# A change to a kernel

A Trainium2 kernel in Tile. Each change is traced through the code before it is run; then its result is given, and at the end why.

## The inputs

From the reference program:

~~~python
D_MODEL = 1024
BATCH = 1
SEQ = 512
DEPTH = 1
CHUNK = 64
Q_BLOCK = 128
EPS = 1e-6
D_FF = 2816
N_MOD = 9
GDN_HEADS = 4
GDN_DK = 128
GDN_DV = 128
CONV_K = 4
MLA_HEADS = 4
MLA_NOPE = 128
MLA_ROPE = 64
MLA_V = 128
MLA_Q_LORA = 384
MLA_KV_LORA = 256
ROPE_BASE = 10000.0
GDN_WIDTH = GDN_HEADS * GDN_DV
MLA_WIDTH = MLA_HEADS * MLA_V
MIX_WIDTH = GDN_WIDTH + MLA_WIDTH
IN_SPLITS = (GDN_HEADS * GDN_DK,
             GDN_HEADS * GDN_DK,
             GDN_WIDTH,
             GDN_WIDTH,
             GDN_HEADS,
             GDN_HEADS,
             MLA_Q_LORA,
             MLA_KV_LORA,
             MLA_ROPE)
N_IN = sum(IN_SPLITS)
IN_OFFSETS = tuple(int(o) for o in np.cumsum(IN_SPLITS)[:-1])
kernel_name = "hybrid_gdn_mla_macaron_adaln_block"
~~~

The reference program's inputs, by name, type and shape:

~~~text
x: float32 [1, 512, 1024]
c: float32 [1, 1024]
positions: int32 [1, 512]
w_ada: float32 [1, 1024, 9216]
b_ada: float32 [1, 9216]
ffn1_w_in: float32 [1, 1024, 5632]
ffn1_w_out: float32 [1, 2816, 1024]
w_in: float32 [1, 1024, 2760]
gdn_conv_w: float32 [1, 4, 1536]
gdn_a_log: float32 [1, 4]
gdn_dt_bias: float32 [1, 4]
gdn_norm_w: float32 [1, 128]
mla_q_norm_w: float32 [1, 384]
mla_w_uq: float32 [1, 384, 768]
mla_kv_norm_w: float32 [1, 256]
mla_w_ukv: float32 [1, 256, 1024]
qkn_q_nope: float32 [1, 128]
qkn_q_rope: float32 [1, 64]
qkn_k_nope: float32 [1, 128]
qkn_k_rope: float32 [1, 64]
mla_out_norm_w: float32 [1, 128]
w_out: float32 [1, 1024, 1024]
ffn2_w_in: float32 [1, 1024, 5632]
ffn2_w_out: float32 [1, 2816, 1024]
~~~

## The kernel

This version passes the check below. Parts that the changes do not touch are left out, as marked.

~~~python
import math
from contextlib import contextmanager
import numpy as np
import concourse.bass as bass
import concourse.tile as tile
from concourse import mybir
from concourse.masks import make_identity
from concourse._compat import with_exitstack
F32 = mybir.dt.float32
F32R = mybir.dt.float32r
I32 = mybir.dt.int32
AF = mybir.ActivationFunctionType
ALU = mybir.AluOpType
AX = mybir.AxisListType
P = 128
NT = 512
D = 1024
KT = D // P
NB = NT // P
DFF = 2816
FT = DFF // P
EPS = 1e-6
HALF = NT // 2
KPARTS = ((0, 8), (8, 8), (16, 6))
PLAIN = 4
STEPS = {0: "up0", 1: "up1", 3: "s2", 4: "s3", 6: "s1", 9: "s4", 12: "gate1"}
def drain(*gens):
    gens = list(gens)
    while gens:
        for g in list(gens):
            if next(g, "end") == "end":
                gens.remove(g)
class Side:
    def __init__(self, wide=1):
        self.todo, self.open, self.wide, self.at = [], [], wide, 0
    def add(self, *gens):
        self.todo.extend(gens)
    def step(self, n=1):
        for _ in range(n):
            while len(self.open) < self.wide and self.todo:
                self.open.append(self.todo.pop(0))
            if not self.open:
                return
            self.at %= len(self.open)
            if next(self.open[self.at], "end") == "end":
                self.open.pop(self.at)
            else:
                self.at += 1
    def flush(self):
        while self.open or self.todo:
            self.step()
class Rates:
    def __init__(self, sides, rates):
        self.sides, self.rates, self.at = sides, rates, 0
    def step(self, n=1):
        self.at += n
        for side, r in zip(self.sides, self.rates):
            side.step(int(self.at * r + .01) - int((self.at - n) * r + .01))
class Block:
    def __init__(self, ctx, tc, ins, out):
        self.ctx, self.tc, self.nc, self.ins, self.out = ctx, tc, tc.nc, ins, out
        self.cp = ctx.enter_context(tc.tile_pool(name="cp", bufs=1))
        self.sp = ctx.enter_context(tc.tile_pool(name="sp", bufs=4))
        self.wp = ctx.enter_context(tc.tile_pool(name="wp", bufs=4))
        self.slots = ctx.enter_context(tc.tile_pool(name="slots", bufs=56))
        self.late = None
        self.psa = ctx.enter_context(tc.tile_pool(name="psa", bufs=3, space=bass.MemoryType.PSUM))
        self.psb = ctx.enter_context(tc.tile_pool(name="psb", bufs=5, space=bass.MemoryType.PSUM))
# ... lines 69 to 72 left out
    def name(self, s):
        self.n += 1
        return f"{s}{self.n}"
    def slot(self, dt=F32, s="s", late=False):
        pool = self.slots if not (late and self.late) else self.late
        return pool.tile([P, NT], dt, tag="slot", name=self.name(s))
    def const(self, shape, dt=F32, s="c"):
        n = self.name(s)
        return self.cp.tile(shape, dt, tag=n, name=n)
    def small(self, w, s="m", bufs=4):
        return self.sp.tile([P, w], F32, tag=f"{s}{w}", name=self.name(s), bufs=bufs)
    def acc(self):
        return self.psa.tile([P, NT], F32, tag="a", name=self.name("pa"))
    def aux(self):
        return self.psb.tile([P, NT], F32, tag="b", name=self.name("pb"))
    def load(self, dst, src):
        return self.nc.sync.dma_start(dst, src)
    @contextmanager
    def traced(self):
        every = self.nc.cur_bb.bb.instructions
        last, found = every[-1], []
        yield found
        found += every[next(k for k in reversed(range(len(every))) if every[k] is last) + 1:]
    def follow(self, ins, name):
        self.tc.add_manual_dep(ins, name, mybir.DependencyInfo(
            mybir.DependencyClass.NoSync, mybir.DependencyReason.DATA), reason="issue order")
    @contextmanager
    def in_order(self):
        with self.traced() as block:
            yield
        self.ends = {}
        for i in block:
            if i.engine in self.ends:
                self.follow(i, self.ends[i.engine])
            self.ends[i.engine] = i.name
    @contextmanager
    def matmuls_in_order(self, after=None):
        self.loose = set()
        with self.traced() as block:
            yield
        for i in block:
            if i.engine == mybir.EngineType.PE and i.name not in self.loose:
                if after:
                    self.follow(i, after)
                after = i.name
        self.last_mm = after
    @contextmanager
    def behind(self):
        ends = self.ends
        with self.traced() as block:
            yield
        for i in block:
            if i.engine in ends:
                self.follow(i, ends[i.engine])
    def table(self, *args, **kw):
        ins = self.nc.scalar.activation(*args, **kw).ins
        if self.tabled:
            self.follow(ins, self.tabled)
        self.tabled = ins.name
# ... lines 132 to 147 left out
    def split_w(self, raw, hi, lo):
        self.nc.scalar.copy(hi, raw)
        self.nc.vector.tensor_tensor(out=lo, in0=raw, in1=hi.bitcast(F32), op=ALU.subtract)
    def w_tiles(self):
        t = lambda dt, tag: self.wp.tile([P, 8, P], dt, tag=tag, name=self.name(tag))
        return t(F32, "wr"), t(F32R, "wh"), t(F32R, "wl")
    def unit(self, src, kts=8):
        raw, hi, lo = self.w_tiles()
        self.load(raw[:, :kts, :], src.rearrange("(k p) f -> p k f", p=P))
        self.split_w(raw[:, :kts, :], hi[:, :kts, :], lo[:, :kts, :])
        return hi, lo
    def unit_wide(self, src):
        raw, hi, lo = self.w_tiles()
        self.load(raw.rearrange("p (k e) f -> p k (e f)", k=4), src.rearrange("(k p) f -> p k f", p=P))
        self.split_w(raw, hi, lo)
        half = lambda w, e: w.rearrange("p (k e) f -> p k e f", k=4)[:, :, e, :]
        return [(half(hi, e), half(lo, e)) for e in range(2)]
    def unit_krab(self):
        w = self.ins["w_in"][0]
        raw, hi, lo = self.w_tiles()
        self.nc.gpsimd.memset(raw[:, :, 72:], 0.0)
        self.load(raw[:, :, 0:64], w[:, 2696:2760].rearrange("(k p) f -> p k f", p=P))
        self.load(raw[:, :, 64:72], w[:, 2048:2056].rearrange("(k p) f -> p k f", p=P))
        self.split_w(raw, hi, lo)
        return hi, lo
# ... lines 173 to 175 left out
        def up(w1, f0, f1):
            for f in range(f0, f1):
                cols(w1, f * P)
                cols(w1, DFF + f * P)
# ... lines 180 to 195 left out
    def prefetch(self, n):
        while len(self.ready) < n and self.specs:
            self.ready.append(self.specs.pop(0)())
    def next_unit(self, ahead=1):
        self.prefetch(1 + ahead)
        return self.ready.pop(0)
    def mm3(self, out, wh, wl, xh, xl, start, stop):
        mm = self.nc.tensor.matmul
        mm(out, wh, xh, start=start, stop=False)
        mm(out, wh, xl, start=False, stop=False)
        mm(out, wl, xh, start=False, stop=stop)
    def dense(self, p, unit, xs, ts=slice(0, NT), k0=0, k1=KT, last=KT - 1, off=0):
        hi, lo = unit
        for k in range(k0, k1):
            xh, xl = xs[k + off]
            self.mm3(p[:, ts], hi[:, k, :], lo[:, k, :], xh[:, ts], xl[:, ts], k + off == 0, k + off == last)
# ... lines 212 to 242 left out
        def raw(b, j):
            pt = self.aux()
            for t in range(4):
                nc.tensor.transpose(pt[:, t * P:(t + 1) * P], self.xtok[b][j][:, t * P:(t + 1) * P], self.ident)
            nc.vector.tensor_copy(xall[:, 4 * j:4 * j + 4, b * P:(b + 1) * P], pt.rearrange("p (t c) -> p t c", t=4))
        tiles = [(b, j) for b in range(NB) for j in range(2)]
# ... lines 249 to 259 left out
        def columns(kt, sg, pg):
            k = slice(kt, kt + 1)
            for m in range(2):
                nc.tensor.matmul(pg[:, 256 + m:257 + m], sg[:, m * P:m * P + P], self.sel4, start=True, stop=True)
            nc.vector.tensor_tensor(out=self.c1[:, k], in0=pg[:, 256:257], in1=self.vT[:, k], op=ALU.add)
            nc.vector.scalar_tensor_tensor(out=self.c2[:, k], in0=pg[:, 257:258], scalar=1.0, in1=self.vT[:, 8 + kt:9 + kt],
                                           op0=ALU.add, op1=ALU.add)
        def weights(kt):
            raw, hi, lo = loads[kt][1]
            self.split_w(raw[:, :6, :], hi[:, :6, :], lo[:, :6, :])
            return hi, lo
# ... lines 271 to 317 left out
    def phase0_load(self, kt):
        a1, win = self.ins["w_ada"][0], self.ins["ffn1_w_in"][0]
        a = self.p0.tile([P, KT, 2, P], F32, tag="ar", name=self.name("ar"))
        w = self.w_tiles()
        def ada():
            for m in range(2):
                self.load(a[:, :, m, :], a1[:, m * D + kt * P:m * D + (kt + 1) * P].rearrange("(k p) n -> p k n", p=P))
        ada()
        self.loaded = self.load(w[0][:, :6, :].rearrange("p (m j) f -> p m (j f)", m=2),
                  win[kt * P:(kt + 1) * P, :].rearrange("p (m f) -> p m f", m=2)[:, :, :384])
        return a, w
    def phase0_cols(self, kt, a):
        nc = self.nc
        pg = self.aux()
        for q in range(4):
            for e in range(2):
                kc = 2 * q + e
                nc.tensor.matmul(pg[32 * q:32 * q + 32, :256], self.sc[:, kc:kc + 1].to_broadcast([P, 32]),
                                 a[:, kc], start=(e == 0), stop=(e == 1), tile_position=(0, 32 * q))
        sg = self.slot(s="sg")[:, :256]
        nc.scalar.copy(sg, pg[:, :256])
        return sg, pg
    def new_h(self):
        self.h = [(self.slot(F32R, "hh"), self.slot(F32R, "hl")) for _ in range(KT)]
    def rstd_diag(self, v):
        return self.diag(self.rms_cols(v, v.shape[1], D))
    def diag(self, r):
        nc = self.nc
        n = r.shape[1]
        dg = self.slot(s="dg")
        for i in range(n):
            nc.vector.tensor_scalar(out=dg[:, i * P:(i + 1) * P], in0=self.ident, scalar1=r[:, i:i + 1], scalar2=None,
                                    op0=ALU.mult)
        return dg
    def spread_diag(self, dg, n):
        nc = self.nc
        pr = self.aux()
        nc.tensor.matmul(pr[:, :n * P], self.ones, dg[:, :n * P], start=True, stop=True)
        rb = self.slot(s="rb")
        nc.scalar.copy(rb[:, :n * P], pr[:, :n * P])
        return rb
# ... lines 359 to 361 left out
        def low(kt, t):
            hh, hl = self.h[kt]
            nc.vector.scalar_tensor_tensor(out=hl[:, ts], in0=t, scalar=shift[:, kt:kt + 1],
                                           in1=hh[:, ts].bitcast(F32), op0=ALU.add, op1=ALU.subtract)
# ... lines 366 to 375 left out
    def square_in(self, t, ts, acc):
        nc = self.nc
        w = ts.stop - ts.start
        if t == 0:
            nc.scalar.activation(acc[:, ts], self.xT[t][:, ts], AF.Square)
            return
        sq = self.slot(s="sq")
        nc.scalar.activation(sq[:, :w], self.xT[t][:, ts], AF.Square)
        eng = nc.gpsimd if w < NT and ts.start == 0 else nc.vector
        eng.tensor_tensor(out=acc[:, ts], in0=acc[:, ts], in1=sq[:, :w], op=ALU.add)
    def norm_half(self, half, acc, j, keep=False):
        ts = slice(half * HALF, half * HALF + HALF)
        dg = self.rstd_diag(self.colsum(acc[:, ts]))
        yield
        rb = self.spread_diag(dg, HALF // P)
        for k in range(0, KT, 2):
            self.modulate(range(k, k + 2), ts, rb, self.mod[j + 1], self.mod[j], self.tm if keep else None)
            yield
# ... lines 394 to 408 left out
    def colsum(self, sq):
        nc = self.nc
        n = sq.shape[1] // P
        pc = self.aux()
        for b in range(n):
            nc.tensor.matmul(pc[:, b:b + 1], sq[:, b * P:(b + 1) * P], self.ones[:, 0:1], start=True, stop=True)
        return pc[:, :n]
    def rms_cols(self, v, n, width):
        nc = self.nc
        ve = self.small(n, "ve")
        nc.vector.tensor_scalar(out=ve, in0=v, scalar1=1.0 / width, scalar2=EPS, op0=ALU.mult, op1=ALU.add)
        return self.rsqrt(ve, n)
    def ada_rest(self, groups, late=False):
# ... lines 422 to 424 left out
        def pair(kc, o):
            src = a1[kc * P:(kc + 2) * P, o:o + NT]
            if late:
                a = [self.slot(s="ar") for _ in range(2)]
                for e in range(2):
                    self.load(a[e], src[e * P:(e + 1) * P])
                return a
            a = self.early.tile([P, 2, NT], F32, tag="ar", name=self.name("ar"), bufs=3)
            self.load(a, src.rearrange("(k p) n -> p k n", p=P))
            return [a[:, e] for e in range(2)]
        for g in groups:
            accs = []
            for c in range(4 * g, min(4 * g + 4, 14)):
                acc = self.slot(s="aa") if late else self.early.tile([P, NT], F32, tag="aa", name=self.name("aa"), bufs=6)
                for kc in range(0, KT, 2):
# ... lines 440 to 445 left out
                    yield
                    if waiting and kc in (2, 4):
                        if next(waiting, "end") == "end":
                            waiting = None
# ... lines 450 to 456 left out
    def ada_columns(self, g, accs):
# ... lines 458 to 469 left out
        col = self.const([P, 4 * n], s="mod")
        src = pt.rearrange("p (s q) -> p s q", s=4)[:, :, 0:32 * n:32]
        bias = self.vT[:, 16 + 16 * g:16 + 16 * g + 4 * n].rearrange("p (q s) -> p s q", s=4)
        nc.vector.tensor_tensor(out=col.rearrange("p (q s) -> p s q", s=4), in0=src, in1=bias, op=ALU.add)
        for h in range(n // 2):
            j = 2 + 2 * g + h
            part = col[:, 8 * h:8 * h + 8]
            if j in (4, 7):
                nc.vector.tensor_scalar(out=part, in0=part, scalar1=1.0, scalar2=None, op0=ALU.add)
            if j in (2, 8):
                nc.vector.tensor_scalar(out=part, in0=part, scalar1=0.5, scalar2=None, op0=ALU.mult)
            self.mod[j] = part
    def glu(self, pg, pu, late=False):
        nc = self.nc
        s = self.slot(s="sg")
        nc.scalar.activation(s, pg, AF.Silu)
        a = self.slot(s="af")
        nc.vector.tensor_tensor(out=a, in0=s, in1=pu, op=ALU.mult)
        ah, al = self.slot(F32R, "ah", late), self.slot(F32R, "al", late)
        nc.scalar.copy(ah, a)
        nc.vector.tensor_tensor(out=al, in0=a, in1=ah.bitcast(F32), op=ALU.subtract)
        return ah, al
    def proj(self, p=None):
        u = self.next_unit()
        p = p or self.acc()
        self.dense(p, u, self.h)
        return p
    def late_enter(self, n):
        self.late_pool = self.tc.tile_pool(name="late", bufs=n)
        self.late = self.late_pool.__enter__()
    def late_exit(self):
        self.late_pool.__exit__(None, None, None)
        self.late = None
    def ffn1(self):
        with self.tc.tile_pool(name="p0", bufs=3) as self.p0:
            with self.in_order():
                pu = self.phase0()
        self.late_pool = self.tc.tile_pool(name="early", bufs=4)
        self.early = self.late_pool.__enter__()
        with self.behind():
            act = [self.glu(pu[f], pu[3 + f]) for f in range(3)]
        side, consts = Side(), Side()
        side.add(self.ada_rest((0, 1)))
        consts.add(self.mixer_consts())
        def units(f0, f1):
            for f in range(f0, f1):
                ps = []
                for _ in range(2):
                    u, p = self.next_unit(), self.acc()
                    for k in (0, 4):
                        self.dense(p, u, self.h, k0=k, k1=k + 4)
                    side.step()
                    ps.append(p)
                side.step(1)
                consts.step()
                act.append(self.glu(*ps, f >= 17))
        with self.behind():
            units(3, 6)
# ... lines 528 to 533 left out
    def down(self, act, gate, norm):
        nc = self.nc
        accum = self.slot(s="na")
        full, ha, hb = slice(0, NT), slice(0, HALF), slice(HALF, NT)
        def finish(t, ts, p):
            nc.vector.scalar_tensor_tensor(out=self.xT[t][:, ts], in0=p[:, ts], scalar=gate[:, t:t + 1],
                                           in1=self.xT[t][:, ts], op0=ALU.mult, op1=ALU.add)
            self.square_in(t, ts, accum)
        def parts(t, ts, units=None, fine=False):
            p = self.acc()
            for i, (k0, n) in enumerate(KPARTS):
                u = units[i] if units else self.next_unit()
                if fine:
                    self.dense(p, u, act, ts, 0, 4, FT - 1, k0)
                    yield
                self.dense(p, u, act, ts, 4 if fine else 0, n, FT - 1, k0)
                yield
            finish(t, ts, p)
# ... lines 552 to 554 left out
        for t in range(last):
            if t == 1:
                self.masks()
            for i, _ in enumerate(parts(t, full)):
                side.step((2, 1, 2)[i])
        side.flush()
        drain(parts(last, ha))
        units = [self.next_unit(ahead=0) for _ in KPARTS]
        with self.matmuls_in_order():
            drain(parts(last + 1, ha, units))
            self.new_h()
            na = self.norm_half(0, accum, norm)
            for i, _ in enumerate(parts(last + 1, hb, units, True)):
                if i in (1, 3, 4):
                    next(na, None)
                if i % 2:
                    self.prefetch(i // 2 + 1)
            for i, _ in enumerate(parts(last, hb)):
                drain(na)
                self.prefetch(3)
        return self.norm_half(1, accum, norm)
    def store(self, t, blocks):
        nc = self.nc
        b0, n = blocks[0], len(blocks)
        p = self.aux()
        for i, b in enumerate(blocks):
            nc.tensor.transpose(p[:, i * P:(i + 1) * P], self.xT[t][:, b * P:(b + 1) * P], self.ident)
        o = self.slot(s="o")
        nc.scalar.copy(o[:, :n * P], p[:, :n * P])
        self.load(self.out[0][b0 * P:(b0 + n) * P, t * P:(t + 1) * P].rearrange("(b p) n -> p b n", p=P),
                  o[:, :n * P].rearrange("p (b n) -> p b n", b=n))
    def ffn2(self, nb):
        with self.tc.tile_pool(name="ws", bufs=1) as self.ws:
            ps = self.first_units(3, nb, 2, (7, 18, 15))
            with self.in_order():
                self.ffn2_rest(ps)
    def token_sums(self, k, which):
        nc, v = self.nc, self.nc.vector
        a, b = self.tm[k], self.tm[k + 4]
        lo, hi = slice(0, HALF), slice(HALF, NT)
        shift = self.mod[6][:, k + 4:k + 5]
        stt = v.scalar_tensor_tensor
        if which == 0:
            self.tv[k] = t = self.slot(s="tv")
            v.tensor_tensor(out=t[:, lo], in0=a[:, lo], in1=a[:, hi], op=ALU.subtract)
            stt(out=t[:, hi], in0=b[:, hi], scalar=shift, in1=t[:, lo], op0=ALU.add, op1=ALU.add)
            names = ("t1", "t2")
        else:
            old, t = self.tv[k], self.slot(s="tv")
            stt(out=t[:, lo], in0=b[:, hi], scalar=self.dsh[:, k:k + 1], in1=a[:, hi], op0=ALU.add, op1=ALU.subtract)
            stt(out=t[:, hi], in0=b[:, lo], scalar=shift, in1=old[:, hi], op0=ALU.add, op1=ALU.subtract, reverse1=True)
            names = ("t3", "t4")
        fh, fl = self.slot(F32R, "fh"), self.slot(F32R, "fl")
        for name, part in zip(names, (lo, hi)):
            self.T[name].append((fh[:, part], fl[:, part]))
        nc.scalar.copy(fh, t)
        yield
        v.tensor_tensor(out=fl, in0=t, in1=fh.bitcast(F32), op=ALU.subtract)
    def pair_tasks(self, f, base, add):
        nc, v, w = self.nc, self.nc.vector, self.ins["ffn2_w_in"][0]
        r = {}
        flat = lambda t: t.rearrange("p k f -> p (k f)")
        A, B = slice(0, NT), slice(NT, 2 * NT)
        def tiles(names, tags, dt, bufs):
            for n, tag in zip(names, tags):
                r[n] = self.ws.tile([P, 2 * NT], dt, tag=tag, name=self.name(tag), bufs=bufs)
        def load():
            for n, c in (("g", f * P), ("u", DFF + f * P)):
                t = self.wp.tile([P, 8, P], F32, tag="wr", name=self.name("wr"))
                self.load(t, w[:, c:c + P].rearrange("(k p) f -> p k f", p=P))
                r[n] = flat(t)
        def sums():
            tiles(("x", "y"), ("sx", "sy"), F32, 1)
            v.tensor_tensor(out=r["y"][:, A], in0=r["g"][:, A], in1=r["g"][:, B], op=ALU.add)
            v.tensor_tensor(out=r["x"][:, A], in0=r["u"][:, A], in1=r["g"][:, A], op=ALU.add)
        def sums2():
            v.scalar_tensor_tensor(out=r["x"][:, B], in0=r["y"][:, A], scalar=-1.0, in1=r["u"][:, A], op0=ALU.mult,
                                   op1=ALU.subtract)
            v.tensor_tensor(out=r["y"][:, B], in0=r["u"][:, B], in1=r["x"][:, B], op=ALU.subtract)
        def hi(name, src, part=slice(0, 2 * NT)):
            def go():
                if name == "g1":
                    r["g1h"], r["g1l"] = self.slot(F32R, "gh"), self.slot(F32R, "gl")
                elif name == "y":
                    tiles(("yh", "yl"), ("yh", "yl"), F32R, 2)
                else:
                    for e in "hl":
                        r[name + e] = flat(self.wp.tile([P, 8, P], F32R, tag="w" + e, name=self.name("w" + e)))
                nc.scalar.copy(r[name + "h"], r[src][:, part])
            return go
        def lo(name, src, part=slice(0, 2 * NT)):
            def go():
                v.tensor_tensor(out=r[name + "l"], in0=r[src][:, part], in1=r[name + "h"].bitcast(F32), op=ALU.subtract)
            return go
        def early_copy(name, part):
            def go():
                if name not in r:
                    r[name] = self.slot(s=name)
                nc.scalar.copy(r[name][:, part], r["A"][:, :HALF])
            return go
        L, H = slice(0, HALF), slice(HALF, NT)
        def both():
            v.tensor_tensor(out=r["cc"], in0=r["cc"], in1=r["BC"], op=ALU.add)
        def gate0():
            v.tensor_tensor(out=r["uc"][:, H], in0=r["uc"][:, L], in1=r["BC"][:, H], op=ALU.add)
            nc.scalar.activation(r["uc"][:, H], r["uc"][:, H], AF.Silu, scale=-1.0)
        def gate1():
            nc.scalar.activation(r["cc"][:, H], r["cc"][:, H], AF.Silu, scale=-1.0)
        def act1():
            v.tensor_tensor(out=r["cc"][:, H], in0=r["cc"][:, H], in1=r["A"][:, :HALF], op=ALU.mult)
        def act0():
            v.tensor_tensor(out=r["cc"][:, L], in0=r["cc"][:, L], in1=r["uc"][:, H], op=ALU.mult)
            r["ah"] = self.slot(F32R, "ah")
            nc.scalar.copy(r["ah"], r["cc"])
        def act_low():
            al = self.slot(F32R, "al")
            v.tensor_tensor(out=al, in0=r["cc"], in1=r["ah"].bitcast(F32), op=ALU.subtract)
            self.act.append((r["ah"], al))
        r["do"] = dict(load=load, sums=sums, sums2=sums2)
        for n, src, part in (("u", "u", slice(0, 2 * NT)), ("x", "x", slice(0, 2 * NT)), ("y", "y", slice(0, 2 * NT)), ("g1", "g", B)):
            r["do"][n] = hi(n, src, part), lo(n, src, part)
        for at, go in ((-11, load), (-7, sums), (-5, sums2), (-6, hi("u", "u")), (-4, lo("u", "u")), (-4, hi("x", "x")),
                       (-3, lo("x", "x")), (-3, hi("y", "y")), (-2, lo("y", "y")), (-1, hi("g1", "g", B)),
                       (0, lo("g1", "g", B)), (1, early_copy("cc", L)), (4, early_copy("uc", L)), (7, early_copy("cc", H)),
                       (8, both), (9, gate1), (11, act1), (13, gate0), (15, act0), (16, act_low)):
            if base > 0 or at > 0:
                add(base + at, go)
        return r
    def product(self, r, what):
        if "A" not in r:
            r["A"], r["BC"] = self.aux(), self.aux()
        L, H = slice(0, HALF), slice(HALF, NT)
        b = lambda k0, ts: [(self.h[k][0][:, ts], self.h[k][1][:, ts]) for k in range(k0, k0 + 4)]
        out, w, part, xs, start, stop = {
            "up0": (r["A"][:, L], "u", 0, b(0, L), True, False), "up1": (r["BC"][:, L], "u", 1, b(4, L), True, True),
            "s2": (r["A"][:, L], "x", 1, self.T["t2"], False, False), "s3": (r["BC"][:, H], "x", 0, self.T["t3"], True, False),
            "s1": (r["A"][:, L], "y", 0, self.T["t1"], False, False), "s4": (r["A"][:, L], "y", 1, b(4, H), False, True),
            "gate1": (r["BC"][:, H], "g1", 0, self.T["t4"], False, True)}[what]
        mm, kw = self.nc.tensor.matmul, dict(skip_group_check=True)
        for k, (xh, xl) in enumerate(xs):
            c = slice(part * NT + k * P, part * NT + k * P + P)
            wh, wl = r[w + "h"][:, c], r[w + "l"][:, c]
            mm(out, wh, xh, start=start and k == 0, stop=False, **kw)
            mm(out, wh, xl, start=False, stop=False, **kw)
            mm(out, wl, xh, start=False, stop=stop and k == 3, **kw)
    def ffn2_rest(self, ps):
        nc = self.nc
        self.act, self.tv = [], [None] * 4
        self.T = {n: [] for n in ("t1", "t2", "t3", "t4")}
        sh = self.mod[6]
        self.dsh = self.const([P, 4], s="dsh")
        nc.vector.tensor_tensor(out=self.dsh, in0=sh[:, 4:8], in1=sh[:, 0:4], op=ALU.subtract)
        w2 = self.ins["ffn2_w_out"][0]
        gate = self.mod[8]
        full = slice(0, NT)
        tasks, fill = {}, {}
        add = lambda at, go: tasks.setdefault(at, []).append(go)
        n = FT - PLAIN
        stop = 7 * (n - 1)
        pairs = [self.pair_tasks(PLAIN + j, 7 * j, add) for j in range(n)]
        def tick(to):
            for at in sorted(t for t in tasks if t <= to):
                for go in tasks.pop(at):
                    go()
        def finish(t, ts, p):
            nc.vector.scalar_tensor_tensor(out=self.xT[t][:, ts], in0=p[:, ts], scalar=gate[:, t:t + 1],
                                           in1=self.xT[t][:, ts], op0=ALU.mult, op1=ALU.add)
        def down(k0, m, start, rate):
            r, first = {}, None
            def load(i):
                raw, hi, lo = self.w_tiles()
                self.load(raw.rearrange("p (k e) f -> p k (e f)", k=4),
                          w2[k0 * P:(k0 + m) * P, 2 * i * P:(2 * i + 2) * P].rearrange("(k p) f -> p k f", p=P))
                r[i] = raw, hi, lo
            def low(i):
                raw, hi, lo = r[i]
                nc.vector.tensor_tensor(out=lo, in0=raw, in1=hi.bitcast(F32), op=ALU.subtract)
            def k_step(t, k):
                if k == 0:
                    r["p"] = self.acc()
                half = lambda w: w.rearrange("p (k e) f -> p k e f", k=4)[:, k, t % 2, :]
                _, hi, lo = r[t // 2]
                xh, xl = self.act[k0 + k]
                self.mm3(r["p"], half(hi), half(lo), xh, xl, k == 0, k == m - 1)
                if k == m - 1:
                    p = r["p"]
                    add(at(t * m + k) + 1, lambda: finish(t, full, p))
            at = lambda i: start + int(i / rate)
            for i in range(KT // 2):
                s = at(2 * m * i)
                do = [lambda i=i: load(i), lambda i=i: nc.scalar.copy(r[i][1], r[i][0]), lambda i=i: low(i)]
                if s < 4:
                    first = do
                    continue
                for a, go in zip((8, 4, 3), do):
                    add(s - a, go)
            for t in range(KT):
                for k in range(m):
                    fill.setdefault(at(t * m + k), []).append(lambda t=t, k=k: k_step(t, k))
            return first
        d0 = down(0, 4, 1, 1.3)
        for c in (1, 2):
            down(4 * c, 4, 28 * c + 10, 32 / 28)
        down(12, 4, 94, 1.28)
        w1 = self.ins["ffn2_w_in"][0]
        def raw(i):
            t = self.wp.tile([P, 8, P], F32, tag="wr", name=self.name("wr"))
            c = (i % 2) * DFF + (i // 2) * P
            self.load(t, w1[:, c:c + P].rearrange("(k p) f -> p k f", p=P))
            return t
        raws, split, accs = {}, {3: self.next_unit(ahead=0)}, {0: ps[0], 1: ps[1], 2: ps[2]}
        def unit_split(i):
            hi, lo = (self.wp.tile([P, 8, P], F32R, tag=t, name=self.name(t)) for t in ("wh", "wl"))
            nc.scalar.copy(hi, raws[i])
            split[i] = hi, lo
            yield
            nc.vector.tensor_tensor(out=lo, in0=raws[i], in1=hi.bitcast(F32), op=ALU.subtract)
        def glu(f):
            s = self.slot(s="sg")
            nc.scalar.activation(s, accs[2 * f], AF.Silu)
            a = self.slot(s="af")
            nc.vector.tensor_tensor(out=a, in0=s, in1=accs[2 * f + 1], op=ALU.mult)
            ah, al = self.slot(F32R, "ah"), self.slot(F32R, "al")
            nc.scalar.copy(ah, a)
            self.act.append((ah, al))
            yield
            nc.vector.tensor_tensor(out=al, in0=a, in1=ah.bitcast(F32), op=ALU.subtract)
        def products(i):
            accs[i] = self.aux() if i == 3 else self.acc()
            self.dense(accs[i], split[i], self.h)
        def of(go):
            if isinstance(go, tuple):
                go[0]()
                yield
                go[1]()
            else:
                go()
        do, do1 = pairs[0]["do"], pairs[1]["do"]
        T = lambda i: self.token_sums(i % 4, i // 4)
        for i in (4, 5, 6, 7):
            raws[i] = raw(i)
        steps = [T(0), T(1), T(2), unit_split(4), glu(0), (products, 3), T(3), unit_split(5), (do["load"],), (products, 4), T(4),
                 glu(1), unit_split(6), T(5), (products, 5), of(do["sums"]), of(do["sums2"]), unit_split(7), (d0[0],), T(6),
                 of(do["u"]), glu(2), (products, 6), of(do["x"]), (do1["load"],), T(7), of(do["y"]), of(tuple(d0[1:])),
                 (products, 7), glu(3), of(do["g1"])]
        waiting = None
        for g in steps:
            if isinstance(g, tuple):
                g[0](*g[1:])
                continue
            next(g, None)
            if waiting:
                next(waiting, None)
            waiting = g
        next(waiting, None)
        k0, m = 16, 6
        units, ends = {}, {}
        def unit_load(t):
            raw = self.wp.tile([P, 8, P], F32, tag="wr", name=self.name("wr"))[:, :m, :]
            self.load(raw, w2[k0 * P:(k0 + m) * P, t * P:(t + 1) * P].rearrange("(k p) f -> p k f", p=P))
            units[t] = [raw]
        def unit_hi(t):
            units[t] += [self.wp.tile([P, 8, P], F32R, tag=w, name=self.name(w))[:, :m, :] for w in ("wh", "wl")]
            nc.scalar.copy(units[t][1], units[t][0])
        def unit_lo(t):
            raw, hi, lo = units[t]
            nc.vector.tensor_tensor(out=lo, in0=raw, in1=hi.bitcast(F32), op=ALU.subtract)
        def steps_of(t, a, b, ts=full):
            if a == 0 and t not in ends:
                ends[t] = self.aux() if t == 3 else self.acc()
            self.dense(ends[t], units[t][1:], self.act[k0:], ts, a, b, m - 1)
        for t, s in enumerate((stop - 5, stop - 3, stop - 1, stop + 1)):
            add(s, lambda t=t: unit_load(t))
        for t, s in enumerate((stop, stop + 2, stop + 4, stop + 6)):
            add(s, lambda t=t: unit_hi(t))
            add(s + 1, lambda t=t: unit_lo(t))
        last = {stop + 2: (0, 0, 2), stop + 4: (0, 2, 4), stop + 5: (1, 0, 2), stop + 7: (1, 2, 4), stop + 8: (2, 0, 2),
                stop + 10: (2, 2, 4), stop + 11: (0, 4, 5)}
        for s in range(0, stop + 13):
            tick(s)
            for j in range(n):
                if s - 7 * j in STEPS:
                    self.product(pairs[j], STEPS[s - 7 * j])
            for go in fill.pop(s, []):
                go()
            if s in last:
                steps_of(*last[s])
        assert not fill
        for t in range(4, KT):
            unit_load(t)
# ... lines 845 to 869 left out
        for half in range(2):
# ... lines 871 to 873 left out
            if half == 0:
                self.store(t - 1, range(NB))
            else:
                self.store(t, range(2))
        self.store(t, range(2, 4))
    def bc(self, col, n, w=P):
        return col.unsqueeze(2).to_broadcast([col.shape[0], n, w])
    def mixer_consts(self):
# ... lines 882 to 885 left out
        with self.tc.issue_after(self.loaded.ins):
            self.load(cw[:48, :], ins["gdn_conv_w"][0].rearrange("j (t p) -> (j t) p", p=P))
            self.load(pos_i, ins["positions"].rearrange("o (b p) -> (o b) p", p=P))
            row = 48
            self.vcol = {}
            for name, n in (("mla_q_norm_w", 3), ("mla_kv_norm_w", 2), ("gdn_norm_w", 1), ("qkn_q_nope", 1),
                            ("qkn_k_nope", 1), ("mla_out_norm_w", 1)):
                self.load(cw[row:row + n, :], ins[name].rearrange("o (t p) -> (o t) p", p=P))
                self.vcol[name] = row
                row += n
            o = 0
            for name, n in (("gdn_a_log", 4), ("gdn_dt_bias", 4), ("qkn_q_rope", 64), ("qkn_k_rope", 64)):
                self.load(vb[:, o:o + n], ins[name][0].partition_broadcast(P))
                o += n
        self.alog, self.dtb, self.gqr, self.gkr = vb[:, 0:4], vb[:, 4:8], vb[:, 8:72], vb[:, 72:136]
# ... lines 901 to 913 left out
        for i in range(32):
            nc.gpsimd.memset(fr[:, i:i + 1], float(np.float32(10000.0 ** (-i / 32.0))))
        ang = self.slot(s="ang")[:, :P]
        av = ang.rearrange("p (b i) -> p b i", b=NB)
# ... lines 918 to 924 left out
        for nm, gain, sc in (("q", self.gqr, 192.0 ** -0.5), ("k", self.gkr, 1.0)):
            both = self.slot(s="rope").rearrange("p (e b c) -> p e b c", e=2, b=NB)
            c, s = both[:, 0], both[:, 1]
            for j in range(2):
                gj = gain[:, 32 * j:32 * j + 32].unsqueeze(1).to_broadcast([P, NB, 32])
                go = gain[:, 32 - 32 * j:64 - 32 * j].unsqueeze(1).to_broadcast([P, NB, 32])
                nc.vector.scalar_tensor_tensor(out=c[:, :, 32 * j:32 * j + 32], in0=cv, scalar=sc, in1=gj, op0=ALU.mult,
                                               op1=ALU.mult)
                nc.vector.scalar_tensor_tensor(out=s[:, :, 32 * j:32 * j + 32], in0=sv, scalar=sc if j else -sc, in1=go,
                                               op0=ALU.mult, op1=ALU.mult)
            self.rope_c[nm], self.rope_s[nm] = c, s
# ... lines 936 to 938 left out
    def masks(self):
        nc = self.nc
        tile = self.slot(s="mk")
        room = iter([tile[:, i * P:(i + 1) * P] for i in range(4)])
        g = nc.gpsimd
        self.emask = next(room)
        g.memset(self.emask, 0.0)
        g.affine_select(out=self.emask, in_=self.emask, pattern=[[1, P]], compare_op=ALU.is_ge, fill=-200.0, base=0,
                        channel_multiplier=-1)
        self.triu = next(room)
# ... lines 949 to 968 left out
    def sincos(self, ang):
# ... lines 970 to 1012 left out
        return cos, sin
    def split(self, src, nm):
        nc = self.nc
        hi, lo = self.slot(F32R, nm + "h"), self.slot(F32R, nm + "l")
        nc.scalar.copy(hi, src)
        nc.vector.tensor_tensor(out=lo, in0=src, in1=hi.bitcast(F32), op=ALU.subtract)
        return hi, lo
    def mul(self, out, a, b, eng=None):
        (eng or self.nc.vector).tensor_tensor(out=out, in0=a, in1=b, op=ALU.mult)
    def dense_units(self, n, side, steps, finish):
        for i in range(n):
            u, p = self.next_unit(), self.acc()
            for k in range(0, 8, 2):
                self.dense(p, u, self.h, k0=k, k1=k + 2)
                side.step(steps)
            finish(i, p)
# ... lines 1029 to 1035 left out
        def gather(ps):
            parts, acc = [], None
            for p in ps:
                parts.append(self.split(p, "lat"))
                sq = self.slot(s="lsq")
                nc.scalar.activation(sq, p, AF.Square)
                if acc is None:
                    acc = sq
                else:
                    nc.vector.tensor_tensor(out=acc, in0=acc, in1=sq, op=ALU.add)
            return parts, acc
# ... lines 1047 to 1093 left out
    def up_mm(self, parts, ws, width, b):
        p = self.acc()
        ts = slice(b * P, (b + 1) * P)
        for kt, (wh, wl) in enumerate(ws):
            xh, xl = parts[kt]
            self.mm3(p[:, :width], xh[:, ts], xl[:, ts], wh[:, :width], wl[:, :width], kt == 0, kt == len(parts) - 1)
        return p
    def up(self, lat, ws, width):
        parts, r = lat
        out = [[None, None] for _ in range(NB)]
        for g in range(2):
            for b in range(NB):
                p = self.up_mm(parts, ws[g], width, b)
                t = self.slot(s="upo")
                self.nc.scalar.activation(t[:, :width], p[:, :width], AF.Copy, scale=r[:, b:b + 1])
                out[b][g] = t
                yield
        return out
# ... lines 1112 to 1126 left out
    def gates(self):
# ... lines 1128 to 1130 left out
        t4 = lambda x: x.rearrange("p (b h) -> p b h", b=NB)
# ... lines 1132 to 1171 left out
        self.rG = self.rows(self.G)
    def rows(self, col):
        nc = self.nc
        pt = self.aux()
        for b in range(NB):
            nc.tensor.transpose(pt[:4, b * P:(b + 1) * P], col[:, 4 * b:4 * b + 4], self.ident)
        r = self.slot(F32R, "rw")
        nc.gpsimd.memset(r[:64, :].bitcast(F32), 0.0)
        nc.scalar.copy(r[:4, :], pt[:4, :])
        nc.vector.tensor_tensor(out=r[32:36, :], in0=pt[:4, :], in1=r[:4, :].bitcast(F32), op=ALU.subtract)
        return r
    def spread(self, rows, h):
        p = self.aux()
        self.nc.tensor.matmul(p, self.sel[:, h, :], rows[:64, :], start=True, stop=True)
        return p
    def decay(self, h):
        nc = self.nc
        pr = self.spread(self.rG, h)
        d = self.slot(s="ed")
        for p in range(NB):
            nc.vector.scalar_tensor_tensor(out=d[:, p * P:(p + 1) * P], in0=pr[:, p * P:(p + 1) * P],
                                           scalar=self.G[:, 4 * p + h:4 * p + h + 1], in1=self.emask,
                                           op0=ALU.subtract, op1=ALU.min)
        self.table(d, d, AF.Exp)
        return d
    def conv(self, p, ct):
        nc = self.nc
        a = self.slot(s="cv", late=True)
        wj = lambda j: self.cwT[:, 12 * j + ct:12 * j + ct + 1]
        nc.scalar.activation(a, p, AF.Copy, scale=wj(3))
        for d in range(1, 4):
            nc.vector.scalar_tensor_tensor(out=a[:, d:], in0=p[:, :NT - d], scalar=wj(3 - d), in1=a[:, d:], op0=ALU.mult,
                                           op1=ALU.add)
        return a
    def token_major(self, ft, p):
        pt = self.aux()
        for h in range(4):
            self.nc.tensor.transpose(pt[:, h * P:(h + 1) * P], ft[h][:, p * P:(p + 1) * P], self.ident)
        return pt
# ... lines 1211 to 1237 left out
    def delta_q(self, qT):
        ss = yield from self.squares(qT)
        self.oe = self.const([P, 16], s="oe")
        self.nc.vector.tensor_scalar(out=self.oe, in0=ss, scalar1=EPS, scalar2=float(P) * EPS, op0=ALU.add, op1=ALU.mult)
        yield
    def by_pairs(self, dst, h, ed, kh, x):
        nc = self.nc
        pa = self.aux()
        for p in range(NB):
            ps = slice(p * P, (p + 1) * P)
            nc.tensor.matmul(pa[:, ps], kh[:, ps], x[:, ps], start=True, stop=True)
        for p in range(NB):
            ps = slice(p * P, (p + 1) * P)
            nc.vector.scalar_tensor_tensor(out=dst[p][:, h * P:(h + 1) * P], in0=pa[:, ps],
                                           scalar=self.kc[:, 4 * p + h:4 * p + h + 1], in1=ed[:, ps],
                                           op0=ALU.mult, op1=ALU.mult)
    def delta_a(self, kT):
        self.at = [self.slot(s="at") for _ in range(NB)]
        self.ed = []
        for h in range(4):
            self.ed.append(self.decay(h))
            yield
            self.by_pairs(self.at, h, self.ed[h], kT[h], kT[h])
            yield
    def delta_qk(self, kT, qT):
        self.qT, self.qk = qT, [self.slot(s="qk") for _ in range(NB)]
        for h in range(4):
            self.by_pairs(self.qk, h, self.ed[h], kT[h], qT[h])
            yield
    def base_blocks(self):
        nc, v = self.nc, self.nc.vector
        a_d = self.dp.tile([16, 4, 32, 32], F32, tag="a_d", name="a_d")
        t_d = self.dp.tile([16, 8, 16, 16], F32, tag="t_d", name="t_d")
# ... lines 1271 to 1304 left out
    def inverse(self, p):
# ... lines 1306 to 1308 left out
        at = self.at[p]
        def flip(src):
            t = self.slot(s="T")
            nc.vector.transpose(out=t, in_=src)
            return t
# ... lines 1314 to 1318 left out
        py = self.aux()
# ... lines 1320 to 1331 left out
        py, y = self.aux(), self.slot(s="Y")
# ... lines 1333 to 1355 left out
        py, y = self.aux(), self.slot(s="Y")
# ... lines 1357 to 1466 left out
    def head_squares(self, o, ss):
        sq = self.slot(s="hn")
        self.nc.scalar.activation(sq, o, AF.Square)
        self.nc.vector.tensor_reduce(out=ss, in_=sq.rearrange("p (h d) -> p h d", h=4), axis=AX.X, op=ALU.add)
    def head_scale(self, o, r):
        on = self.slot(s="on")
        h4 = lambda x: x.rearrange("p (h d) -> p h d", h=4)
        self.mul(h4(on), h4(o), self.bc(r, 4))
        return on
    def head_tiles(self, tiles, gain):
        pt = self.aux()
        for b in range(NB):
            self.nc.tensor.transpose(pt[:, b * P:(b + 1) * P], tiles[b], self.ident)
        t = self.slot(s="nT")
        self.nc.scalar.activation(t, pt, AF.Copy, scale=gain)
        return t
# ... lines 1483 to 1568 left out
    def rope(self, out, x, c, s):
        nc = self.nc
        n = math.prod(x.shape[1:])
        like = lambda t: (t[:, :n].rearrange("p (b h c) -> p b h c", h=x.shape[2], c=64) if len(x.shape) == 4 else
                          t[:, :n].rearrange("p (h c) -> p h c", c=64))
        v1, v2 = like(self.slot(s="rt1")), like(self.slot(s="rt2"))
        nc.vector.tensor_tensor(out=v1, in0=x, in1=c, op=ALU.mult)
        for j in range(2):
            a, b = slice(32 * j, 32 * j + 32), slice(32 - 32 * j, 64 - 32 * j)
            nc.vector.tensor_tensor(out=v2[..., a], in0=x[..., b], in1=s[..., a], op=ALU.mult)
        nc.vector.tensor_tensor(out=out, in0=v1, in1=v2, op=ALU.add)
# ... lines 1580 to 1602 left out
        both = 2 * n <= NT
# ... lines 1604 to 1646 left out
    def mixer(self, nb):
        nc, tc = self.nc, self.tc
        lat = self.latents(nb)
        self.dp = self.ctx.enter_context(tc.tile_pool(name="dp", bufs=1, space=bass.MemoryType.DRAM))
# ... lines 1651 to 1655 left out
        def z_done(i, p):
            z = self.slot(s="z")
            nc.scalar.copy(z, p)
            self.zT.append(z)
        def conv_done(ct0, dst):
            def f(i, p):
                dst.append(self.conv(p, ct0 + i))
            return f
        def silu(tiles):
            for t in tiles:
                self.table(t, t, AF.Silu)
# ... lines 1667 to 1669 left out
        def prepared():
            self.qrT, self.qnT, self.knT = [], [], []
            while self.q is None:
                yield
            yield from self.prep_q(self.q)
            while self.kv is None:
                yield
            k, v = self.kv
            yield from self.prep_k(k)
            att.wide = 2
            att.add(*(self.attend(i, g, v) for g in range(2) for i in range(NB)))
# ... lines 1681 to 1684 left out
        def bases():
            yield from self.base_blocks()
            inv = Side(wide=4)
            inv.add(*(self.inverse(p) for p in range(NB)))
            while inv.open or inv.todo:
                inv.step()
                yield
# ... lines 1692 to 1697 left out
        def solving():
            solves = Side(wide=2)
            solves.add(*(self.solve(p, vT) for p in range(NB)))
            while solves.open or solves.todo:
                solves.step(2)
                yield
# ... lines 1704 to 1708 left out
        def others():
            while att.open or att.todo:
                att.step()
                yield
            fill.add(self.out_attended())
# ... lines 1714 to 1721 left out
        def loosely(side, n):
            with self.traced() as block:
                side.step(n)
            self.loose.update(i.name for i in block)
# ... lines 1726 to 1741 left out
                    def half():
                        while len(gated.todo) + len(gated.open) > 2:
                            yield
                        yield from self.out_half(0, accum)
# ... lines 1746 to 1788 left out
def tile_block(ctx, tc, ins, out):
    k = Block(ctx, tc, ins, out)
    k.plan_units()
    k.setup()
    act = k.ffn1()
    nb = k.down(act, k.mod[2], 3)
    nb = k.mixer(nb)
    k.late_exit()
    k.ffn2(nb)
_INS = ['x', 'c', 'positions', 'w_ada', 'b_ada', 'ffn1_w_in', 'ffn1_w_out', 'w_in', 'gdn_conv_w', 'gdn_a_log',
        'gdn_dt_bias', 'gdn_norm_w', 'mla_q_norm_w', 'mla_w_uq', 'mla_kv_norm_w', 'mla_w_ukv', 'qkn_q_nope',
        'qkn_q_rope', 'qkn_k_nope', 'qkn_k_rope', 'mla_out_norm_w', 'w_out', 'ffn2_w_in', 'ffn2_w_out']
def kernel(**inputs):
# ... lines 1802 to 1806 left out
    for name in _INS:
        a = _np.ascontiguousarray(inputs[name])
        arrays[f"in_{name}"] = a
        ins[name] = nc.dram_tensor(f"in_{name}", a.shape, mybir.dt.from_np(a.dtype), kind="ExternalInput").ap()
    out = nc.dram_tensor("out_x", (1, NT, D), F32, kind="ExternalOutput").ap()
# ... lines 1812 to 1816 left out
~~~

## The check

Each version is built for the chip and then run in the instruction-level simulator with its race detector on. The run must end, and the outputs must be finite and agree with the reference within bounds. A version can fail by a data race, a semaphore race, a deadlock, NaN or inf, wrong values, a read of memory that it has not written, or a refusal by the build. The simulator fills memory that was never written with NaN and refuses most reads of bytes that still belong to an earlier tile. Tile gives a tile its slot at its first write; tiles of one tag take their slots in the order in which the code first writes them, while other ready work may be reordered; a deadlock over slots is found when the kernel is built.

## Change 1, to the kernel above

~~~diff
--- before.py
+++ after.py
@@ -618,19 +618,23 @@
         def tiles(names, tags, dt, bufs):
             for n, tag in zip(names, tags):
                 r[n] = self.ws.tile([P, 2 * NT], dt, tag=tag, name=self.name(tag), bufs=bufs)
+        rows = lambda c, k0, n: w[k0 * P:(k0 + n) * P, c:c + P].rearrange("(k p) f -> p k f", p=P)
+        cg, cu = f * P, DFF + f * P
         def load():
-            for n, c in (("g", f * P), ("u", DFF + f * P)):
+            tiles(("x",), ("sx",), F32, 2)
+            for n, c in (("g", cg), ("u", cu)):
                 t = self.wp.tile([P, 8, P], F32, tag="wr", name=self.name("wr"))
-                self.load(t, w[:, c:c + P].rearrange("(k p) f -> p k f", p=P))
+                self.load(t, rows(c, 0, 8))
                 r[n] = flat(t)
+            self.load(r["x"][:, A].rearrange("p (k f) -> p k f", k=4), rows(cu, 0, 4))
         def sums():
-            tiles(("x", "y"), ("sx", "sy"), F32, 1)
-            v.tensor_tensor(out=r["y"][:, A], in0=r["g"][:, A], in1=r["g"][:, B], op=ALU.add)
-            v.tensor_tensor(out=r["x"][:, A], in0=r["u"][:, A], in1=r["g"][:, A], op=ALU.add)
+            for n, k0 in (("x", 0), ("g", 4)):
+                nc.gpsimd.dma_start(r[n][:, A].rearrange("p (k f) -> p k f", k=4), rows(cg, k0, 4), accum_op=ALU.add)
         def sums2():
-            v.scalar_tensor_tensor(out=r["x"][:, B], in0=r["y"][:, A], scalar=-1.0, in1=r["u"][:, A], op0=ALU.mult,
+            v.scalar_tensor_tensor(out=r["x"][:, B], in0=r["g"][:, A], scalar=-1.0, in1=r["u"][:, A], op0=ALU.mult,
                                    op1=ALU.subtract)
-            v.tensor_tensor(out=r["y"][:, B], in0=r["u"][:, B], in1=r["x"][:, B], op=ALU.subtract)
+        def sums3():
+            v.tensor_tensor(out=r["u"][:, A], in0=r["u"][:, B], in1=r["x"][:, B], op=ALU.subtract)
         def hi(name, src, part=slice(0, 2 * NT)):
             def go():
                 if name == "g1":
@@ -670,14 +674,15 @@
             al = self.slot(F32R, "al")
             v.tensor_tensor(out=al, in0=r["cc"], in1=r["ah"].bitcast(F32), op=ALU.subtract)
             self.act.append((r["ah"], al))
-        r["do"] = dict(load=load, sums=sums, sums2=sums2)
-        for n, src, part in (("u", "u", slice(0, 2 * NT)), ("x", "x", slice(0, 2 * NT)), ("y", "y", slice(0, 2 * NT)), ("g1", "g", B)):
+        r["do"] = dict(load=load, sums=sums, sums2=sums2, sums3=sums3)
+        for n, src, part in (("u", "u", slice(0, 2 * NT)), ("x", "x", slice(0, 2 * NT)), ("y", "g", slice(0, 2 * NT)), ("g1", "u", A)):
             r["do"][n] = hi(n, src, part), lo(n, src, part)
-        for at, go in ((-11, load), (-7, sums), (-5, sums2), (-6, hi("u", "u")), (-4, lo("u", "u")), (-4, hi("x", "x")),
-                       (-3, lo("x", "x")), (-3, hi("y", "y")), (-2, lo("y", "y")), (-1, hi("g1", "g", B)),
-                       (0, lo("g1", "g", B)), (1, early_copy("cc", L)), (4, early_copy("uc", L)), (7, early_copy("cc", H)),
-                       (8, both), (9, gate1), (11, act1), (13, gate0), (15, act0), (16, act_low)):
-            if base > 0 or at > 0:
+        for i, (at, go) in enumerate(((-10, load), (-9, sums), (-5, hi("u", "u")), (-4, lo("u", "u")), (-4, sums2), (-3, hi("x", "x")), (-3, sums3),
+                       (-2, lo("x", "x")), (-1, hi("y", "g")), (0, lo("y", "g")), (0, hi("g1", "u", A)),
+                       (1, lo("g1", "u", A)), (1, early_copy("cc", L)), (4, early_copy("uc", L)), (7, early_copy("cc", H)),
+                       (8, both), (9, gate1), (11, act1), (13, gate0), (15, act0), (16, act_low))):
+            by_hand = 12 if base == 0 else 2 if base == 7 else 0
+            if i >= by_hand:
                 add(base + at, go)
         return r
     def product(self, r, what):
@@ -688,8 +693,8 @@
         out, w, part, xs, start, stop = {
             "up0": (r["A"][:, L], "u", 0, b(0, L), True, False), "up1": (r["BC"][:, L], "u", 1, b(4, L), True, True),
             "s2": (r["A"][:, L], "x", 1, self.T["t2"], False, False), "s3": (r["BC"][:, H], "x", 0, self.T["t3"], True, False),
-            "s1": (r["A"][:, L], "y", 0, self.T["t1"], False, False), "s4": (r["A"][:, L], "y", 1, b(4, H), False, True),
-            "gate1": (r["BC"][:, H], "g1", 0, self.T["t4"], False, True)}[what]
+            "s1": (r["A"][:, L], "y", 0, self.T["t1"], False, False), "s4": (r["A"][:, L], "g1", 0, b(4, H), False, True),
+            "gate1": (r["BC"][:, H], "y", 1, self.T["t4"], False, True)}[what]
         mm, kw = self.nc.tensor.matmul, dict(skip_group_check=True)
         for k, (xh, xl) in enumerate(xs):
             c = slice(part * NT + k * P, part * NT + k * P + P)
@@ -793,10 +798,10 @@
         T = lambda i: self.token_sums(i % 4, i // 4)
         for i in (4, 5, 6, 7):
             raws[i] = raw(i)
-        steps = [T(0), T(1), T(2), unit_split(4), glu(0), (products, 3), T(3), unit_split(5), (do["load"],), (products, 4), T(4),
-                 glu(1), unit_split(6), T(5), (products, 5), of(do["sums"]), of(do["sums2"]), unit_split(7), (d0[0],), T(6),
-                 of(do["u"]), glu(2), (products, 6), of(do["x"]), (do1["load"],), T(7), of(do["y"]), of(tuple(d0[1:])),
-                 (products, 7), glu(3), of(do["g1"])]
+        steps = [T(0), T(1), T(2), unit_split(4), glu(0), (products, 3), T(3), unit_split(5), (do["load"],), (do["sums"],), (products, 4), T(4),
+                 glu(1), unit_split(6), T(5), (products, 5), unit_split(7), (d0[0],), of(do["sums2"]), T(6),
+                 of(do["u"]), glu(2), of(do["sums3"]), (products, 6), of(do["x"]), (do1["load"],), (do1["sums"],), T(7), of(do["y"]),
+                 of(tuple(d0[1:])), (products, 7), glu(3), of(do["g1"])]
         waiting = None
         for g in steps:
             if isinstance(g, tuple):
~~~

### Trace

1. The diff, hunk by hunk.
 - `pair_tasks`, first part: `load` also creates `x` (tag `sx`, bufs now 2) and DMAs the upper half of the up weights into `x[:, A]`. `sums` becomes two gpsimd DMAs with `accum_op=ALU.add` into `x[:, A]` and `g[:, A]`. `sums2` reads `g[:, A]`. New `sums3` writes `u[:, A]`. Tag `sy` disappears.
 - Task table: `y` is split from `g`, `g1` from `u[:, A]`; times shift; `by_hand` skips 12, 2 or 0 entries.
 - `product`: `s4` takes `g1` part 0, `gate1` takes `y` part 1.
 - `steps`: `sums` directly after `load` for pairs 0 and 1, `sums2` later, `sums3` added.

2. Are the values the same? Write gA, gB, uA, uB for the halves. The old code had y.A = gA+gB, x.A = uA+gA, x.B = -(gA+gB)-uA, y.B = uB-x.B and g1 = gB. New: x.A is loaded from `rows(cu, 0, 4)` = uA, then `rows(cg, 0, 4)` = gA is added. g.A gets `rows(cg, 4, 4)` = gB added, giving gA+gB, and g.B stays gB. x.B = -(g.A)-uA, as before. u.A becomes uB-x.B, the old y.B. So `y` from `g` is (gA+gB, gB) and `g1` is the old y.B. `s1` uses y part 0, `gate1` y part 1 at column offset 512, `s4` g1 part 0. `g1h` is [P, 512] and part 0 spans columns 0 to 511. Every product keeps its old operand.

3. Is u.A overwritten before the split of `u` has read it? For pairs 1 and later: `hi("u")` at -5, `lo("u")` at -4, `sums2` at -4, `sums3` at -3. For pair 0 the driver runs `next(g)` and then `next(waiting)`: `of(do["u"])` issues hi; `glu(2)` starts, then lo u is issued; `of(do["sums3"])` comes next. Lo u precedes sums3. The scalar read by hi u against the vector write of u.A crosses engines, and these are ordinary pool tiles, whose WAR edge Tile tracks. `sums2`, which reads uA, is also earlier.

4. Counting the hand-skipped entries. Indices 0 to 11 are load, sums, hi u, lo u, sums2, hi x, sums3, lo x, hi y, lo y, hi g1, lo g1. Index 12 is the first `early_copy`. Pair 0 issues exactly those twelve through `steps`: load, sums, sums2, u, sums3, x, y, g1. Pair 1 skips load and sums, and `steps` contains `(do1["load"],)` and `(do1["sums"],)`; its next entry lands at 7-5 = 2. Pair 2 loads at 14-10 = 4. No entry is lost or doubled.

5. Accumulating DMAs. They are issued from gpsimd, where the Trainium skill (DMA: Bandwidth & Descriptors) places per-element accumulate. Both sides are fp32, so there is no cast. Destinations are SBUF with partitions in dim 0, shape [128, 4, 128], each element named once. The same page warns that an accumulate beside another access of the same bytes loses data. The earlier accesses are the sync loads of `g` and `x[:, A]`; the tiles overlap, so the gpsimd DMA waits for their completion. The two accumulates write different tiles. The following readers (`sums2`, hi x, hi y) depend on them in the same way.

6. First writes of x. `x[:, A]` is written by the load and `x[:, B]` by `sums2`; hi x reads all 1024 columns. For pair 0, `of(do["sums2"])` precedes `of(do["x"])`; for others -4 precedes -3. `g` and `u` are loaded whole. `sums3` reads x.B after sums2. No unwritten byte is read.

7. Space. The old `ws` had sx and sy at 4096 bytes each; the new one has sx at 2 × 4096. The sum is unchanged. In time, x_j lives from -10 to lo x at -2 and x_{j+1} starts at -3, so two are live and two suffice.

8. Tag `yh`/`yl`, bufs 2. Pair j is now read until `gate1` at 7j+12, and pair j+2 writes yh at 7j+14-1 = 7j+13, after that product in program order. The copy can wait on the matmul, which needs T4 and y_j, both earlier. There is no cycle. `g1` slots live 0 to 9, instead of -1 to 12.

9. Does `wr` (bufs 4) deadlock, since `u` now lives until lo g1 at base+1? By hand: raws 4 to 7 fill four; g0 and u0 follow raw 4 and raw 5, whose splits need nothing from pair 0. Lo of split 5 is issued at the start of T(4), before sums2 waits. D0 follows raw 6, g1 raw 7, and u1 waits for g0 at lo y, which does not need u1. In the loop the D loads of `down(0, 4, 1, 1.3)` come at -1, 5, 11. g2/u2 load at 4; g2 is first needed at 5 by `sums`, u2 at 9 by hi u; g1 and u1 leave at 7 and 8. g3/u3 and D3 load at 11; D3 is needed at 15, and g2 leaves at 14. Steady state: u_{j+1} is needed at 7j+2, while g_j leaves at 7j and u_j at 7j+1. At the end: pair 17 loads at 109, its u is needed at 114, and pair 16 leaves at 112 and 113. Unit loads at 114, 116, 118, 120 are needed at 119, 121, 123, 125; pair 17 leaves at 119 and 120. Every load gets a slot from work that does not wait for that load.

10. Tag `wh`/`wl`, bufs 4. At tick 3: x0, D0, u1, D1 are four. At tick 4 hi x1 is a fifth and waits. x0 is released by `s3` at step 4, and x0's splits come earlier. That product precedes the step's `fill`, so no matmul ahead of the release needs the blocked scalar copy. `sums3` on vector in the same tick does not need it either. Tick 11 (x1, D1, u2, D2, then x2) and tick 18 repeat this. At tick 102 D102 is fifth behind x98, released by `s3` at step 102. At 109 x112 waits for x105, released at 109. At 123 and 125 exactly four are live. The suspected deadlock does not form.

11. PSUM. STEPS and the start/stop flags are unchanged. `both` at 8 still reads BC after `s3` at 4, `gate0` at 13 follows `gate1` at 12, and `act1` at 11 follows `s4` at 9. G1's lo at 1 and y's lo at 0 precede all their products.

12. Queues. Gpsimd in the printed part of `ffn2_rest` has only these accumulates, in pair order, as the sync loads are; each waits for its own loads. `in_order` adds edges in program order, which those waits follow. `first_units` and the lines after 844 are left out; the end of the loop hands over the same unit tiles.

13. Weighing. No fault was found. The riskiest new access is the accumulate into `g[:, A]` and `x[:, A]`, closed by `nc.gpsimd.dma_start(... accum_op=ALU.add)` on tiles whose load and readers Tile orders. Next come the overwrite of `u[:, A]`, closed by lo u standing ahead of sums3, and slot pressure on `wr` and `wh`. The forecast is that the version passes, with a remaining doubt about slots.

Verdict before the run: it passes the check (chance of passing: 84 in 100).

### Result

The version passed the check. It also gave the right result on a Trainium2 chip.

## Why change 1 passed

A near version read memory that it had not written, or went out of bounds:

~~~text
RuntimeError: Attempt to read data for sbuf tensor cc1439_7106 (id: 1147) accessed memory that's potentially conflicting with
  - tv1383_6835 (line 78, id: 1098)
~~~

From that version to this one:

~~~diff
--- before.py
+++ after.py
@@ -678,9 +678,10 @@
         for n, src, part in (("u", "u", slice(0, 2 * NT)), ("x", "x", slice(0, 2 * NT)), ("y", "g", slice(0, 2 * NT)), ("g1", "u", A)):
             r["do"][n] = hi(n, src, part), lo(n, src, part)
-        for at, go in ((-10, load), (-9, sums), (-5, hi("u", "u")), (-4, lo("u", "u")), (-4, sums2), (-3, hi("x", "x")), (-3, sums3),
+        for i, (at, go) in enumerate(((-10, load), (-9, sums), (-5, hi("u", "u")), (-4, lo("u", "u")), (-4, sums2), (-3, hi("x", "x")), (-3, sums3),
                        (-2, lo("x", "x")), (-1, hi("y", "g")), (0, lo("y", "g")), (0, hi("g1", "u", A)),
                        (1, lo("g1", "u", A)), (1, early_copy("cc", L)), (4, early_copy("uc", L)), (7, early_copy("cc", H)),
-                       (8, both), (9, gate1), (11, act1), (13, gate0), (15, act0), (16, act_low)):
-            if base > 0 and not (base == 7 and at < -8) or at > 1:
+                       (8, both), (9, gate1), (11, act1), (13, gate0), (15, act0), (16, act_low))):
+            by_hand = 12 if base == 0 else 2 if base == 7 else 0
+            if i >= by_hand:
                 add(base + at, go)
         return r
~~~

The easiest place to break is the split of pair 0's tasks between the hand-written `steps` and the tick table. In the passing kernel before the change, `if base > 0 or at > 0` separated them by time, because `lo("g1", "g", B)` stood at 0 and `early_copy("cc", L)` at 1. The change puts `lo("g1", "u", A)` at 1 too, so no test on `at` alone can drop one and keep the other.

`by_hand = 12 if base == 0 else 2 if base == 7 else 0` counts entries instead. Indices 0 to 11 are what `steps` issues for pair 0, and index 12 is `early_copy("cc", L)`, which stays. Pair 1 skips exactly `load` and `sums`.

The near version used `or at > 1`, so pair 0 lost `early_copy("cc", L)`. The copy at 7 then created `cc` and wrote only its `H` half, while `both` at 8 reads all of `cc`. The message fits: a read of `cc1439_7106` met bytes of `tv1383_6835`, an earlier tile. The message names no reading instruction; `both` of pair 0 is the likely one. The rule on another tile's bytes is the simulator's. From the code, the lost copy also leaves out part of the product, so the near version would be wrong on a chip as well; not run there.

The trace in hindsight. The forecast was right. Step 4 decided it: it counts the twelve entries, puts `early_copy` at index 12, matches them with `steps`, and gives pair 1 its two by hand. Recounted, this holds. It does not say that two entries now share time 1, which is the trap the near version met. The slot counts of steps 8 to 10 recount correctly, for instance `x112` behind `x105`, released by `s3` at 109. The pass settles the doubt about `wr` and `wh` slots left in step 13, and the chip result supports the order of the accumulating DMAs in step 5. Step 12 notes that `first_units` and later lines are left out; no verdict rested on them.

To carry over. When a task table is re-timed and a filter on time decides which entries run by hand, list for each base the entries kept and dropped, and check that every half of a tile read whole still has its writer.
